# A change to a kernel

A Trainium2 kernel in Tile. Each change is traced through the code before it is run; then its result is given, and at the end why.

## The inputs

From the reference program:

~~~python
D_MODEL = 1024
BATCH = 1
SEQ = 256
DEPTH = 2
FOX_HEADS = 8
FOX_HEAD_DIM = 64
FOX_WIDTH = FOX_HEADS * FOX_HEAD_DIM
MLA_HEADS = 8
MLA_NOPE_DIM = 64
MLA_ROPE_DIM = 32
MLA_V_DIM = 64
MLA_WIDTH = MLA_HEADS * MLA_V_DIM
D_MIX = FOX_WIDTH + MLA_WIDTH
Q_LORA_RANK = 256
KV_LORA_RANK = 128
ROPE_THETA = 10000.0
IN_WIDTH = 3 * FOX_WIDTH + FOX_HEADS + Q_LORA_RANK + KV_LORA_RANK + MLA_ROPE_DIM
Q_BLOCK = 128
N_GROUPS = 8
EXPERTS_PER_GROUP = 4
N_EXPERTS = N_GROUPS * EXPERTS_PER_GROUP
TOP_K_IN_GROUP = 2
D_EXPERT = 256
EXPERT_BLOCK = 128
NORM_EPS = 1e-6
MIX_WIDTH = D_MODEL // 2
RET_HEAD_DIM = 128
RET_HEADS = MIX_WIDTH // RET_HEAD_DIM
RET_CHUNK = 128
ROPE_BASE = 10000.0
RWKV_HEAD_DIM = 64
RWKV_HEADS = MIX_WIDTH // RWKV_HEAD_DIM
DECAY_LORA = 64
AAA_LORA = 64
GATE_LORA = 128
CONV_WIDTH = 3
N_BRANCHES = 3
RET_COLS = 4 * MIX_WIDTH
RWKV_COLS = 3 * MIX_WIDTH + DECAY_LORA + AAA_LORA + GATE_LORA
CONV_COLS = 3 * MIX_WIDTH
N_GROUPS_2 = 4
TOP_K = 2
def setup_inputs(seed=0):
    out = dict(first_inputs(seed))
    for name, value in second_inputs(seed + 1).items():
        if name != "x":
            out[name + "_2"] = value
    return out
def setup_inputs(seed=0):
    import zlib
    import numpy as np
    out = dict(_drawn_inputs(seed))
    spreads = {}
    factors = {'q_norm': 2.889,
     'norm1_g_2': 3.206,
     'norm2_g_2': 3.994,
     'final_norm_g_2': 8.601,
     'b_ada_2': 2.672,
     'b_gate_2': 8.0,
     'ret_gn_g_2': 8.0,
     'rwkv_k_k_2': 17.804,
     'rwkv_gn_g_2': 29.979,
     'b_router_group_2': 22.755,
     'b_router_expert_2': 7.081}
    for name, (base, spread) in spreads.items():
        noise = np.random.default_rng([zlib.crc32(name.encode()), seed]).standard_normal(out[name].shape)
        drawn = base * np.exp(spread * noise) if base else spread * noise
        out[name] = __import__('jax').numpy.asarray(drawn.astype(out[name].dtype))
    for name, factor in factors.items():
        out[name] = (out[name] * factor).astype(out[name].dtype)
    return out
~~~

## The kernel

This version passes the check below. Parts that the changes do not touch are left out, as marked.

~~~python
import math
from contextlib import ExitStack, contextmanager, nullcontext
import numpy as np
import concourse.bass as bass
import concourse.tile as tile
from concourse import mybir
from concourse.bass import ds
F32 = mybir.dt.float32
BF = mybir.dt.bfloat16
F32R = mybir.dt.float32r
I32 = mybir.dt.int32
AF = mybir.ActivationFunctionType
OP = mybir.AluOpType
AX = mybir.AxisListType
PSUM = bass.MemoryType.PSUM
S, D = 256, 1024
NE = 32
CAP = 32
# ... lines 19 to 25 stand in the diff
    for name, n in parts:
        table[name] = (off, n)
        off += n
    return table, off
CORE, NCORE = _cols([("ident", 128), ("tri_s", 128), ("iota", 32), ("iotam", 32), ("over", 8), ("m05", 16),
# ... lines 31 to 37 stand in the diff
ROT, NROT = _cols([("inv16", 16), ("inv64", 64)])
C2, NC2 = _cols([("msn", 128), ("msk", 128), ("msl", 64), ("b1t", 64), ("b1l", 64), ("eye", 64), ("lev", 320),
                 ("sel2", 2), ("blk1", 128)])
def fill(table, n, values):
    c = np.zeros((128, n), np.float32)
# ... lines 43 to 46 left out
def consts1():
    p = np.arange(128)
    sel = np.zeros((128, 8))
    for h in range(8):
        sel[[h, 8 + h, 16 + h], h] = 1.0
    return fill(C1, NC1, dict(tri_i=p[:, None] <= p[None, :],
                              cmask=np.where(p[None, :] > p[:, None], -BIG, 0.0),
                              sel24=sel))
def consts2():
    p = np.arange(128)
    r, c = (p % 64)[:, None], np.arange(64)[None, :]
    lev = [(r // m % 2 == 1) & (c // m == r // m - 1) for m in (2, 4, 8, 16, 32)]
    blk = (p[:, None] // 64 == p[None, :] // 64)
    return fill(C2, NC2, dict(msn=np.concatenate([r < c, -1.0 * (r <= c)], 1), msk=np.concatenate([r < c, r <= c], 1),
                              msl=c < r, b1t=(r % 2 == 0) & (c == r + 1), b1l=(r % 2 == 1) & (c == r - 1), eye=r == c,
                              lev=np.concatenate(lev, 1), sel2=blk[:, ::64], blk1=blk))
def decay_consts():
    j, i = np.arange(128)[:, None], np.arange(256)[None, :]
    rel = i - j
    out = np.zeros((128, 4, 256), np.float64)
    for h in range(4):
        out[:, h] = np.where(rel >= 0, np.exp(math.log1p(-2.0 ** (-5.0 - h)) * np.maximum(rel, 0)), 0.0) * 128 ** -0.5
    return out.astype(np.float32).reshape(128, 1024)
def rot_consts():
    f = lambda n: (np.float32(10000.0) ** (-np.arange(n, dtype=np.float32) / np.float32(n)))[None, :]
    return fill(ROT, NROT, dict(inv16=f(16), inv64=f(64)))
def core_consts():
    p = np.arange(128)
    return fill(CORE, NCORE, dict(ident=np.eye(128), tri_s=p[:, None] < p[None, :], iota=np.arange(32)[None, :],
                                  iotam=np.arange(32)[None, :] - 64, over=32.0 * np.arange(1, 9)[None, :],
                                  m05=-0.5, fold=(p[:, None] % 32 == np.arange(12)[None, :]), one=1.0, eps=EPS))
# ... lines 78 to 86 left out
def lay(w):
    return w.reshape(-1, 128, w.shape[1]).transpose(1, 0, 2).reshape(-1)
def pack_wu(uq, ukv):
    q = uq.reshape(2, 2, 128, 8, 96)
    kv = ukv.reshape(2, 128, 8, 128)
# ... lines 92 to 97 stand in the diff
        self.engine, self.seq, self.next, self.head = engine, [], 0, 0
        self.pools, self.live, self.held = {}, {}, []
    def ring(self, name, pool, cap):
        self.pools[name] = (pool, cap)
# ... lines 102 to 104 left out
    def pump(self):
        while self.next < len(self.seq):
            rings, parts = self.seq[self.next]
            ring = next((r for r in rings if r in self.pools and self.live[r] < self.pools[r][1]), None)
            if ring is None:
                return
            t = self.pools[ring][0].tile([128, 4096], F32, tag="w" + ring, name="w" + ring)
            for dst, src in parts:
                with self.tc.issue_after(self.last.ins) if self.last is not None else nullcontext():
                    self.last = self.engine.dma_start(dst(t), src)
# ... lines 115 to 127 left out
class Kernel:
    def __init__(self, ctx, tc, a, out):
        self.ctx, self.tc, self.nc, self.a, self.out = ctx, tc, tc.nc, a, out
        nc = self.nc
        g = self.glob = ctx.enter_context(tc.tile_pool(name="glob", bufs=1, reuse_waits="tile"))
        self.st = Stream(tc, nc.sync)
        self.offset = {}
        self.nsplit, self.wbufs = 0, 2
        self.H = g.tile([128, 2, D], F32, name="H")
        for t in range(2):
            nc.sync.dma_start(self.H[:, t], a["x"][128 * t:128 * t + 128])
        self.core = g.tile([128, NCORE], F32, name="core")
        nc.sync.dma_start(self.core, a["core"])
        self.tri_bf = g.tile([128, 128], BF, name="tri_bf")
        nc.vector.tensor_copy(self.tri_bf, self.c("tri_s"))
        self.ident_bf = g.tile([128, 128], BF, name="ident_bf")
        nc.vector.tensor_copy(self.ident_bf, self.c("ident"))
        self.ones_bf = g.tile([128, 128], BF, name="ones_bf")
        nc.vector.memset(self.ones_bf, 1.0)
        self.ident = self.c("ident")
        self.logits = g.tile([128, 2, 40], F32, name="logits")
        self.rstd = g.tile([128, 2], F32, name="rstd2")
    def ring(self, ctx, name, cap, pump=True, side=None):
        pool = ctx.enter_context(self.tc.tile_pool(name="ring" + name, bufs=cap, reuse_waits="tile", side=side))
# ... lines 152 to 156 left out
    def hold_pool(self, ctx, name):
        self.hold = name
        ctx.callback(lambda: self.st.pools.pop(name))
        return ctx.enter_context(self.tc.tile_pool(name="hold" + name, bufs=1, reuse_waits="tile"))
# ... lines 161 to 167 left out
    def split(self, pool, src, shape, tags=("wh", "wl"), pool_every=0):
# ... lines 169 to 210 left out
    def split_n(self, pool, w, kk, n):
# ... lines 212 to 214 left out
        src = w[:, 2 * kk:2 * kk + 2, :n]
# ... lines 216 to 223 left out
        nc.vector.tensor_tensor(lo, src, hi.bitcast(F32), op=OP.subtract)
        return [(hi[:, c], lo[:, c]) for c in range(4)]
    def out_proj(self, pool, psum, work, mg, gate_row, part, tag="t5", bufs=4):
# ... lines 227 to 257 left out
    def route_start(self, sb, psum, tag, wr, npart, bufs=1):
# ... lines 259 to 292 left out
    def normed(self, sb, work, psum, flat, hold, gain, shift=None):
        nc = self.nc
        r = self.row_rstd(sb, [flat("junk"), flat("junk")])
        dg = work.tile([128, 2, 128], F32, name="dg", tag="t5", bufs=3)
        self.norm_diag = nc.vector.tensor_tensor(dg, self.ident[:, None, :].to_broadcast([128, 2, 128]),
                                r[:, :, None].to_broadcast([128, 2, 128]), op=OP.mult)
        hs = hold.tile([128, 4, 4, 256], F32R, name="hT", tag="w" + self.hold)
        hi, lo = (hs[:, 0], hs[:, 2]), (hs[:, 1], hs[:, 3])
        out = []
        for kk in range(4):
            p = psum[kk % len(psum)].tile([128, 2, 2, 128], F32, name="pT", tag="mm")
            for i in range(2):
                for t in range(2):
                    k = 2 * kk + i
                    nc.tensor.matmul(p[:, i, t], lhsT=self.H[:, t, 128 * k:128 * k + 128], rhs=dg[:, t], start=True,
                                     stop=True)
            for i in range(2):
                k = 2 * kk + i
                h, l = hi[k // 4][:, k % 4], lo[k // 4][:, k % 4]
                src, g = p[:, i].rearrange("p t s -> p (t s)"), gain[:, k:k + 1]
                if shift is None:
                    self.norm_act = nc.scalar.activation(h, src, AF.Copy, scale=g)
                    self.norm_dve = nc.vector.scalar_tensor_tensor(l, src, g, h.bitcast(F32), op0=OP.mult, op1=OP.subtract)
                else:
                    b = shift[:, k:k + 1]
                    nc.scalar.activation(h, src, AF.Identity, scale=g, bias=b)
                    f = work.tile([128, 256], F32, name="hf", tag="shm")
                    if i:
                        nc.scalar.activation(f, src, AF.Identity, scale=g, bias=b)
                    else:
                        nc.vector.tensor_scalar(f, src, g, b, op0=OP.mult, op1=OP.add)
                    nc.vector.tensor_tensor(l, f, h.bitcast(F32), op=OP.subtract)
                out.append((h, l))
        return out
    def add_moe_loads(self, blk, l, rings):
        gu, dn = self.a[f"gu{blk}_{l}"], self.a[f"dn{blk}_{l}"]
        whole = lambda t: t
        if blk == 1:
            for p in range(NE // 2):
# ... lines 332 to 337 left out
                cut = 2 if p == NE // 2 - 1 else 1
# ... lines 339 to 351 left out
    def add_tiles(self, name, widths, rings):
        o = self.offset.get(name, 0)
        for n in widths:
            src = self.a[name][o:o + 128 * n].rearrange("(p x) -> p x", p=128)
# ... lines 356 to 362 left out
    def rotary_tables(self, blk, name, n, out):
# ... lines 364 to 367 left out
        with self.tc.tile_pool(name="rott", bufs=1, reuse_waits="tile") as sb:
# ... lines 369 to 407 left out
    def ada(self, sc, z, bias, mod, work, psum):
# ... lines 409 to 417 left out
        part = work.tile([128, 512], F32, name="adapart", tag="t5", bufs=3)
        nc.scalar.copy(part, pa)
        pc = psum.tile([128, 4, 12], F32, name="padac", tag="ad", bufs=1)
        for i in range(4):
            nc.tensor.matmul(pc[:, i], lhsT=part[:, 128 * i:128 * i + 128], rhs=self.c("fold"), start=True, stop=True)
        mv, bv = (x.rearrange("p (c i) -> p c i", i=4) for x in (mod, bias))
        nc.vector.tensor_tensor(mv, pc.rearrange("p i c -> p c i"), bv, op=OP.add)
    def row_of(self, psum, dst, col, tag="mm"):
        nc = self.nc
        for c in range(2):
            p = psum.tile([128, 4, 128], F32, name="prow", tag=tag)
            for i in range(4):
                k = 4 * c + i
                nc.tensor.matmul(p[:, i], lhsT=col[:, k:k + 1].to_broadcast([128, 128]), rhs=self.ident, start=True,
                                 stop=True)
# ... lines 433 to 439 stand in the diff
            early = ExitStack()
            eslots = early.enter_context(tc.tile_pool(name="m2e", bufs=nslot["s"], reuse_waits="tile", side="right"))
            sb = ctx.enter_context(tc.tile_pool(name="m2", bufs=1, reuse_waits="tile"))
            work = ctx.enter_context(tc.tile_pool(name="m2w", bufs=2, reuse_waits="tile"))
            psum = ctx.enter_context(tc.tile_pool(name="m2p", bufs=4, space=PSUM, reuse_waits="tile"))
            flat = lambda name, dt=F32, tag="s": (eslots if tag == "s" else slots).tile([128, 1024], dt, name=name, tag=tag,
                                                                                        bufs=nslot[tag])
            dflat = lambda name, dt=F32: flat(name, dt, "d")
            feat = lambda name, tag="s": flat(name, F32, tag).rearrange("p (c s) -> p c s", c=4)
# ... lines 449 to 461 stand in the diff
            nc.scalar.dma_start(cst, self.a["c2"])
            cv = lambda name: cst[:, C2[name][0]:C2[name][0] + C2[name][1]]
# ... lines 464 to 481 stand in the diff
            tproj = lambda w: self.tok_units(work, psum, w, 512, hT)
            def shifted(dst, w, c, mc):
                p = fproj(w, c)
                m = work.tile([128, 256], F32, name="shm", tag="shm")
                nc.scalar.activation(m, p, AF.Copy, scale=pv("mu")[:, mc:mc + 1])
# ... lines 487 to 504 left out
            def gates(br):
                gt = [feat("gt", "d"), feat("gt", "d")]
                for hc in range(2):
                    w = next_w()
                    for c in range(4):
                        b = pv("b_gate")[:, 8 * br + 4 * hc + c:8 * br + 4 * hc + c + 1]
# ... lines 511 to 534 left out
            def dense():
# ... lines 536 to 623 left out
                for c in range(4):
                    p = ch([128, 256], "pyr")
                    for t in range(2):
                        nc.tensor.transpose(p[:, 128 * t:128 * t + 128], ro[:, t, 128 * c:128 * c + 128], self.ident)
                    nc.vector.tensor_scalar(yr[:, c], p, pv("ret_gn")[:, c:c + 1], None, op0=OP.mult)
# ... lines 629 to 632 left out
                self.open_hold(hold)
# ... lines 634 to 641 left out
            wa = carve([128, 256])
            gd = sb.tile([128, 256], F32, name="gd")
            shifted(wa, w, 0, 12)
            shifted(gd, w, 1, 13)
            self.st.done()
            nc.scalar.activation(gd, gd, AF.Sigmoid)
            nc.scalar.activation(wa[:64], wa[:64], AF.Tanh)
            def project(name, m0, tag="s"):
                dst = feat(name, tag)
                w = next_w()
                for c in range(4):
                    shifted(dst[:, c], w, c, m0 + c)
# ... lines 654 to 659 stand in the diff
                cc = slice(128 * c, 128 * c + 128)
                p = ch([128, 256], "plw")
                nc.tensor.matmul(p, lhsT=wal[:64, cc], rhs=wa[:64], start=True, stop=True)
                nc.scalar.activation(lw[:, c], p, AF.Sigmoid, bias=pv("w0")[:, c:c + 1])
                p = ch([128, 256], "pla")
                nc.tensor.matmul(p, lhsT=wal[64:, cc], rhs=wa[64:], start=True, stop=True)
                nc.scalar.activation(a_[:, c], p, AF.Sigmoid, bias=pv("a0")[:, c:c + 1])
# ... lines 667 to 673 left out
            for c in range(4):
                nc.vector.tensor_scalar(kk[:, c], k_[:, c], pv("k_k")[:, c:c + 1], None, op0=OP.mult)
            nc.scalar.activation(sq, kk, AF.Square)
            pn = ch([128, 2, 8], "pn")
            for t in range(2):
# ... lines 679 to 687 stand in the diff
            nc.vector.scalar_tensor_tensor(k_, sq, 1.0, k_, op0=OP.add, op1=OP.mult)
            kt = k_
            r_ = project("r", 0)
            pk = ch([8, 2, 128], "pk")
            for t in range(2):
                nc.tensor.transpose(pk[:, t], kr[:, t], self.ident)
            v_ = project("v", 8, "t")
            krT = carve([8, 256])
            nc.vector.tensor_copy(krT, pk.rearrange("p t s -> p (t s)"))
            for c in range(4):
                p = ch([128, 256], "pkr")
                for i in range(2):
                    h = 2 * c + i
                    nc.tensor.matmul(p[64 * i:64 * i + 64], lhsT=self.ident[:8, h:h + 1].to_broadcast([8, 64]), rhs=krT,
# ... lines 702 to 718 left out
            for c in range(4):
                nc.vector.scalar_tensor_tensor(r_[:, c], r_[:, c], pv("r_k")[:, c:c + 1], kt[:, c], op0=OP.mult,
# ... lines 721 to 736 left out
            NA, MB, X, Y = ([None] * 2 for _ in range(4))
# ... lines 738 to 814 left out
            for q in range(4):
# ... lines 816 to 820 left out
                def acc(p, lhs, rhs, first):
# ... lines 822 to 824 left out
                kr = lambda k: lambda c: KRv[c // 2][:, c % 2, q, k]
# ... lines 826 to 861 left out
                nc.tensor.matmul(p, lhsT=pv("g_lora")[:, 128 * c:128 * c + 128], rhs=gd, start=True, stop=True)
# ... lines 863 to 870 left out
            part = lambda c: self.route_part(psum, "ch", 2, flat("rT", F32, "t"), junk, 4 * c, 4)
            self.out_proj(work, psum, work, ms, g1, part, bufs=3)
            self.route_end(sb, row)
    def mixer1(self, l, prm, cst, bf, cs, nslot, hold, early, filler):
        nc, tc = self.nc, self.tc
        pv = lambda name: prm[:, P1[name][0]:P1[name][0] + P1[name][1]]
        cos, sin = cs
        with ExitStack() as ctx:
            slots = ctx.enter_context(tc.tile_pool(name="m1s", bufs=nslot, reuse_waits="tile"))
            sb = ctx.enter_context(tc.tile_pool(name="m1", bufs=1, reuse_waits="tile"))
            work = ctx.enter_context(tc.tile_pool(name="m1w", bufs=2, reuse_waits="tile"))
            flat = lambda name, dt=F32: slots.tile([128, 1024], dt, name=name, tag="s")
            feat = lambda name: flat(name).rearrange("p (c s) -> p c s", c=4)
            tokm = lambda name: flat(name).rearrange("p (t d) -> p t d", t=2)
            att = ctx.enter_context(tc.tile_pool(name="m1r", bufs=2, space=PSUM, reuse_waits="tile"))
            first = ExitStack()
            psum = first.enter_context(tc.tile_pool(name="m1p", bufs=2, space=PSUM, reuse_waits="tile"))
            tri, ones, cmask, sel = cst
            hT = self.normed(sb, work, [psum, att], flat, hold, pv("attn_norm"))
# ... lines 890 to 905 left out
            wr = pv("router").rearrange("p (k c) -> p k c", k=8)
# ... lines 907 to 922 left out
            for i in range(3):
                part = d3[:, :, 8 * i:8 * i + 8]
# ... lines 925 to 972 left out
            qn, kn, mv = feat("qn"), feat("kn"), tokm("mv")
# ... lines 974 to 984 left out
            for t in range(2):
                hh = slice(8 * t, 8 * t + 8)
# ... lines 987 to 1075 left out
            psum = ctx.enter_context(tc.tile_pool(name="m1q", bufs=2, space=PSUM, reuse_waits="tile"))
# ... lines 1077 to 1085 left out
            acc = [[psum.tile([128, 512], F32, name=f"acc{t}{c}", bufs=1) for c in range(2)] for t in range(2)]
# ... lines 1087 to 1110 left out
    def routing(self, blk, sb, small, psum):
# ... lines 1112 to 1133 left out
        gs = small.tile([128, 2], F32, name="gs")
        nc.vector.tensor_reduce(gs, ge, axis=AX.X, op=OP.add)
# ... lines 1136 to 1153 left out
        nc.vector.scalar_tensor_tensor(den, e2, 1.0, gs, op0=OP.add, op1=OP.mult)
# ... lines 1155 to 1158 left out
        G = sb.tile([128, 2, NE], F32, name="G")
        nc.vector.tensor_tensor(o1, o1, g1[:, :, None].to_broadcast([128, 2, NE]), op=OP.mult)
        nc.vector.tensor_tensor(o2, o2, g2[:, :, None].to_broadcast([128, 2, NE]), op=OP.mult)
        nc.vector.tensor_tensor(G, o1, o2, op=OP.add)
# ... lines 1163 to 1166 left out
        posm = sb.tile([128, 2, NE], F32, name="posm")
        nc.vector.scalar_tensor_tensor(posm, pp, 1.0, A, op0=OP.add, op1=OP.mult)
        nc.vector.tensor_scalar(posm, posm, -1.0, None, op0=OP.add)
# ... lines 1170 to 1172 left out
        cnt = small.tile([NE, 1], F32, name="cnt")
        nc.vector.tensor_copy(cnt, pc)
        nb = small.tile([NE, 8], F32, name="nb")
        nc.vector.tensor_scalar(nb, self.c("over")[:NE], cnt, None, op0=OP.is_lt)
        nblk = sb.tile([NE, 1], F32, name="nblk")
        nc.vector.tensor_reduce(nblk, nb, axis=AX.X, op=OP.add)
        nblk_bf = sb.tile([NE, 1], BF, name="nblk_bf")
        nc.vector.tensor_copy(nblk_bf, nblk)
        pn = psum.tile([1, 1], F32, name="pn", tag="tr")
        nc.tensor.matmul(pn, lhsT=nblk_bf, rhs=self.ones_bf[:NE, 0:1], start=True, stop=True)
        novf = sb.tile([1, 1], I32, name="novf")
        nc.vector.tensor_copy(novf, pn)
        return G, posm, nblk, nblk_bf, novf
    def gather(self, psum, xg, disp, gain, shift, w):
        nc = self.nc
        for half in range(2):
            p = psum.tile([128, 4, w], F32, name="pg", tag="ga")
            for i in range(4):
                k = 4 * half + i
                for t in range(2):
                    nc.tensor.matmul(p[:, i], lhsT=self.H[:, t, 128 * k:128 * k + 128], rhs=disp[:, t],
                                     start=t == 0, stop=t == 1)
            for i in range(4):
                k = 4 * half + i
                nc.scalar.activation(xg[:, k], p[:, i], AF.Identity, scale=gain[:, k:k + 1],
# ... lines 1198 to 1212 stand in the diff
        with ExitStack() as ctx:
            ringb = self.ring(ctx, "b", nring)
# ... lines 1215 to 1223 stand in the diff
            state = {}
            gate_row = None
            def prepare(q):
                disp = work.tile([128, 2, 4, CAP], BF, name="disp")
# ... lines 1228 to 1242 stand in the diff
                for t in range(2):
                    nc.tensor.transpose(pt[:, t], gd[:, t].rearrange("p e s -> p (e s)"), self.ident)
                P = work.tile([128, 2, 128], F32, name="P")
                nc.scalar.copy(P, pt)
                for c in range(2):
                    for t in range(2):
                        nc.tensor.matmul(acc[2 * t + c], lhsT=P[:, t], rhs=Y[:, 512 * c:512 * c + 512],
                                         start=q == 0, stop=q == NE // 4 - 1, skip_group_check=True)
            prepare(0)
            def project(u, gus):
                q, i = divmod(u, per)
                xg = state[q][0]
                pgu = psum.tile([128, 256], F32, name="pgu", tag="gu")
                if blk == 1:
                    gv = [g.rearrange("p (k j c) -> p k j c", k=8, j=2) for g in gus]
                    for k in range(8):
                        for ab in range(2):
                            for j in range(2):
                                r, e = 32 * (2 * ab + j), 2 * i + ab
                                nc.tensor.matmul(pgu[r:r + 32], lhsT=xg[:, k, 32 * e:32 * e + 32], rhs=gv[ab][:, k, j],
                                                 start=k == 0, stop=k == 7)
                else:
                    gv = [g.rearrange("p (k j c) -> p k j c", k=4, j=4) for g in gus]
                    for k in range(8):
                        for j in range(4):
                            nc.tensor.matmul(pgu[32 * j:32 * j + 32], lhsT=xg[:, k, 32 * i:32 * i + 32],
                                             rhs=gv[k // 4][:, k % 4, j], start=k == 0, stop=k == 7)
                return pgu
            def down(u, dn, pgu):
                q, i = divmod(u, per)
                Y = state[q][2]
                es = [2 * i, 2 * i + 1] if blk == 1 else [i]
                hT = self.hidden(work, psum, pgu)
                nj = 2 if blk == 1 else 4
                dv = dn.rearrange("p (a j c) -> p a j c", a=len(es), j=nj)
                pd = psum.tile([128, 2, 256], F32, name="pd", tag="pd")
                for ab, e in enumerate(es):
                    for jj in range(nj):
                        for jo in range(4):
                            c0 = 32 * (nj * ab + jj)
                            nc.tensor.matmul(pd[32 * jo:32 * jo + 32, ab], lhsT=hT[:, c0:c0 + 32],
# ... lines 1284 to 1287 left out
                for ab, e in enumerate(es):
                    for jo in range(4):
                        dst, src = Y[32 * e:32 * e + 32, 256 * jo:256 * jo + 256], pd[32 * jo:32 * jo + 32, ab]
                        nc.vector.tensor_copy(dst, src)
            for u in range(units - 1):
                q, i = divmod(u, per)
                if u == per:
                    tables = self.overflow_tables(sb, work, psum, G, posm, nblk, nblk_bf)
                gus = [self.st.get() for _ in range(2)]
                dn = self.st.get()
                pgu = project(u, gus)
# ... lines 1299 to 1306 stand in the diff
            def last():
                down(units - 1, dn, project(units - 1, gus))
                combine(NE // 4 - 1)
            def fetch(b):
                return self.overflow_fetch(blk, l, sb, work, psum, ringb, tables, gain, shift, b)
            gus = [self.st.get() for _ in range(2)]
            dn = self.st.get()
            nv = nc.values_load(novf[0:1, 0:1], min_val=0, max_val=NOV - 1)
            with tc.If(nv > 0) as over:
                fetched = fetch(None)
                last()
                self.overflow_block(blk, work, psum, acc, fetched)
                with tc.If(nv > 1):
                    with tc.For_i(1, nv, 1) as b:
                        self.overflow_block(blk, work, psum, acc, fetch(b))
            with over.Else():
# ... lines 1323 to 1338 stand in the diff
        nc = self.nc
        iota = self.c("iota")
        ps = psum.tile([NE, 1], F32, name="pst", tag="tr")
        nc.tensor.matmul(ps, lhsT=self.tri_bf[:NE, :NE], rhs=nblk_bf, start=True, stop=True)
# ... lines 1343 to 1347 left out
        nc.vector.tensor_scalar(hit, rel, nblk, None, op0=OP.is_lt)
# ... lines 1349 to 1369 left out
        for t in range(2):
            pt = psum.tile([NE, 2, 128], F32, name="ptg", tag="tr")
            nc.tensor.transpose(pt[:, 0], posm[:, t], self.ident)
            nc.tensor.transpose(pt[:, 1], G[:, t], self.ident)
# ... lines 1374 to 1377 left out
        for t in range(2):
# ... lines 1379 to 1381 left out
            nc.vector.scalar_tensor_tensor(ptab[:, t], base, -float(CAP), pt[:, 0], op0=OP.mult, op1=OP.add)
            nc.vector.tensor_copy(gtab[:, t], pt[:, 1])
        return eid, ptab, gtab
    def overflow_fetch(self, blk, l, sb, work, psum, ringb, tables, gain, shift, b):
# ... lines 1386 to 1388 left out
        sl = slice(0, 1) if b is None else ds(b, 1)
# ... lines 1390 to 1396 left out
        gu, dn = self.a[f"gu{blk}_{l}"], self.a[f"dn{blk}_{l}"]
        tiles = []
        if blk == 1:
# ... lines 1400 to 1410 left out
            nc.sync.dma_start(d, dn[ds(ev, 1)].rearrange("a p x -> p (a x)"))
        disp = sb.tile([128, 2, CAP], F32, name="odisp")
        nc.vector.tensor_tensor(disp, iota[:, None, :].to_broadcast([128, 2, CAP]),
                                pcol.to_broadcast([128, 2, CAP]), op=OP.is_equal)
# ... lines 1415 to 1421 stand in the diff
            nc.tensor.transpose(pt[:, t], gdo[:, t], self.ident)
        P = work.tile([128, 2, 128], F32, name="P")[:CAP]
        nc.scalar.copy(P, pt)
        return tiles, d, xo, P
# ... lines 1426 to 1432 stand in the diff
            w = tiles[0] if blk == 1 else tiles[k // 4]
            kw = 8 if blk == 1 else 4
            wv = w.rearrange("p (k j c) -> p k j c", k=kw, j=nj)
            for j in range(nj):
# ... lines 1437 to 1449 stand in the diff
        for jj in range(nj):
            for jo in range(4):
                nc.tensor.matmul(pd[32 * jo:32 * jo + 32], lhsT=hT[:, 32 * jj:32 * jj + 32],
                                 rhs=dv[:, jj, 256 * jo:256 * jo + 256], start=jj == 0,
                                 stop=jj == nj - 1)
        for jo in range(4):
            nc.vector.tensor_copy(Yo[:, 256 * jo:256 * jo + 256], pd[32 * jo:32 * jo + 32])
        for c in range(2):
            for t in range(2):
                nc.tensor.matmul(acc[2 * t + c], lhsT=P[:, t], rhs=Yo[:, 512 * c:512 * c + 512],
                                 start=False, stop=True, skip_group_check=True)
    def final_norm(self, gain, last):
        nc, tc = self.nc, self.tc
        with tc.tile_pool(name="fin", bufs=1, reuse_waits="tile") as sb:
            row = sb.tile([128, D], F32, name="frow")
            nc.scalar.dma_start(row, gain.to_broadcast([128, D]))
            ss = sb.tile([128, 2], F32, name="ss")
            gained = []
            for t in range(2):
                junk = sb.tile([128, D], F32, name=f"fx{t}")
                nc.scalar.activation(junk, self.H[:, t], AF.Square, accum_out=ss[:, t:t + 1])
                gained.append(sb.tile([128, D], F32, name=f"fg{t}"))
                nc.vector.tensor_tensor(gained[t], self.H[:, t], row, op=OP.mult)
            ms = sb.tile([128, 2], F32, name="ms")
            nc.vector.tensor_scalar(ms, ss, 1.0 / D, EPS, op0=OP.mult, op1=OP.add)
# ... lines 1475 to 1481 left out
    def run(self):
# ... lines 1483 to 1494 left out
        with ExitStack() as ctx:
            prms = ctx.enter_context(tc.tile_pool(name="prm1", bufs=1, reuse_waits="tile"))
# ... lines 1497 to 1502 left out
            small = {}
            for name, n in (("b_ada", 96), ("cvec", 8)):
                small[name] = prms.tile([128, n], F32, name=name)
                early.append((small[name], a[name]))
            self.cvec = small["cvec"]
            prm1 = []
            for l in range(2):
                prm1.append(prms.tile([128, NP1], F32, name=f"prm1{l}"))
                (early.append if l else lambda x: nc.sync.dma_start(*x))((prm1[l], a["prm1"][l]))
            c1 = prms.tile([128, NC1], F32, name="c1")
            nc.sync.dma_start(c1, a["c1"])
            self.st.seq[0][1].extend((lambda t, d=d: d, src) for d, src in early)
            cv = lambda name: c1[:, C1[name][0]:C1[name][0] + C1[name][1]]
            cmask = prms.tile([128, 128], BF, name="cmask")
            nc.gpsimd.tensor_copy(cmask, cv("cmask"))
            sel = prms.tile([24, 8], BF, name="sel24")
            nc.gpsimd.tensor_copy(sel, cv("sel24")[:24])
            cst = (cv("tri_i"), self.c("one").to_broadcast([128, 128]), cmask, sel)
            self.ring(ctx, "a", RINGS["a"])
            for l in range(2):
                prm = prm1[l]
# ... lines 1524 to 1527 left out
                def filler(w, p):
# ... lines 1529 to 1532 left out
                    self.ada(sc, z, small["b_ada"][:, 48 * l:48 * l + 48], mods[l], w, p)
                o = P1["ffn_norm"][0]
                with ExitStack() as held:
                    hold = self.hold_pool(held, "pq"[l])
                    self.mixer1(l, prm, cst, rows[:, l, :8], cs1, RINGS["s1"], hold, early, filler)
                    self.moe(1, l, prm[:, o:o + 8], None, None, RINGS["b1"])
# ... lines 1539 to 1547 stand in the diff
                o = P2["norm2"][0]
                nc.vector.scalar_tensor_tensor(gs2, mod[:, 32:40], 1.0, prm[:, o:o + 8], op0=OP.add, op1=OP.mult)
                hold = self.hold_pool(held, "rs"[l])
                spare = held.enter_context(tc.tile_pool(name="spare", bufs=2, reuse_waits="tile"))
                held.callback(lambda name="xy"[l]: self.st.pools.pop(name))
                self.mixer2(l, prm, mod, cs2, RINGS["s2"], hold, spare, "xy"[l], lambda: self.ring(held, "ef"[l], RINGS["e"], side="right"),
                            gs2, rows[:, l, 8:])
                self.moe(2, l, gs2, mod[:, 24:32], mod[:, 40:48], RINGS["b2"])
                held.close()
            self.final_norm(a["fin2"], True)
def _feat(v):
    return v.reshape(-1, 128).T
def _pack(inp):
    x = {n: np.ascontiguousarray(v) for n, v in inp.items()}
    o = dict(core=core_consts(), c1=consts1(), c2=consts2(), decay=decay_consts(), rot=rot_consts(),
             x=x["x"].reshape(S, D), pos1=x["positions"].reshape(1, S), pos2=x["positions_2"].reshape(1, S),
             cvec=np.ascontiguousarray(_feat(x["c_2"])), fin1=x["final_norm"].reshape(1, D),
             fin2=x["final_norm_g_2"].reshape(1, D))
    wu = pack_wu(x["w_uq"], x["w_ukv"])
    o["b_ada"] = np.concatenate([_feat(x["b_ada_2"][l]) for l in range(2)], 1)
# ... lines 1568 to 1573 stand in the diff
    def router(g, e, l):
        w = np.concatenate([g[l], e[l]], 1)
        return w.reshape(8, 128, -1).transpose(1, 0, 2).reshape(128, -1)
    for l in range(2):
        o[f"wm1_{l}"] = np.concatenate([lay(x["w_in"][l][:, c0:c1]) for c0, c1 in IN1] + [wu[l].reshape(-1)]
                                       + [lay(x["w_o"][l][512 * c:512 * c + 512]) for c in range(2)])
        o[f"wada_{l}"] = np.concatenate([lay(x["w_ada_2"][l][:, 512 * c:512 * c + 512]) for c in range(12)])
        o[f"wm2_{l}"] = np.concatenate([lay(x[n][l][c] if n == "w_branch_2" else x[n][l][:, c[0]:c[1]])
                                        for n, c, _ in mixer2_tiles()])
        for name, src in (("attn_norm", "attn_norm"), ("q_norm", "q_norm"), ("kv_norm", "kv_norm"),
                          ("fox_out", "fox_out_norm"), ("mla_out", "mla_out_norm"), ("ffn_norm", "ffn_norm")):
            put(prm1, P1, l, name, _feat(x[src][l]))
        put(prm1, P1, l, "router", router(x["w_group"], x["w_router"], l))
# ... lines 1587 to 1603 stand in the diff
    from concourse.bass_utils import run_bass_kernel_spmd
    nc = bacc.Bacc("TRN2", target_bir_lowering=False, num_devices=1)
    arrays, aps = {}, {}
    for name, v in _pack({n: np.asarray(v) for n, v in inputs.items()}).items():
        arrays[f"in_{name}"] = v
        aps[name] = nc.dram_tensor(f"in_{name}", v.shape, mybir.dt.from_np(v.dtype), kind="ExternalInput").ap()
    out = nc.dram_tensor("out", (1, S, D), F32, kind="ExternalOutput").ap()
    with tile.TileContext(nc, schedule_with_timeline_sim=True) as tc:
        with ExitStack() as ctx:
# ... lines 1613 to 1615 left out
~~~

## The check

Each version is built for the chip and then run in the instruction-level simulator with its race detector on. The run must end, and the outputs must be finite and agree with the reference within bounds. A version can fail by a data race, a semaphore race, a deadlock, NaN or inf, wrong values, a read of memory that it has not written, or a refusal by the build. The simulator fills memory that was never written with NaN and refuses most reads of bytes that still belong to an earlier tile. Tile gives a tile its slot at its first write; tiles of one tag take their slots in the order in which the code first writes them, while other ready work may be reordered; a deadlock over slots is found when the kernel is built.

## Change 1, to the kernel above

~~~diff
--- before.py
+++ after.py
@@ -19,7 +19,7 @@
 NOV = 16
 BIG = 1e30
 EPS = 1e-6
-RINGS = dict(a=3, c=3, b1=3, b2=2, s1=8, e=2, s2=dict(s=8, d=6, t=3))
+RINGS = dict(a=3, c=3, b1=3, b2=3, s1=8, e=2, s2=dict(s=8, d=6, t=3))
 MOE = {1: dict(ng=8, epg=4), 2: dict(ng=4, epg=8)}
 def _cols(parts):
     off, table = 0, {}
@@ -31,7 +31,8 @@
                      ("fold", 12), ("one", 1), ("eps", 1)])
 P1, NP1 = _cols([("attn_norm", 8), ("q_norm", 2), ("kv_norm", 1), ("fox_out", 4), ("mla_out", 4), ("ffn_norm", 8),
                  ("router", 8 * 40)])
-P2, NP2 = _cols([("norm1", 8), ("norm2", 8), ("b_gate", 24), ("ret_gn", 4), ("mu", 14), ("w0", 4),
+P2, NP2 = _cols([("norm1", 8), ("norm2", 8)])
+M2, NM2 = _cols([("b_gate", 24), ("ret_gn", 4), ("mu", 14), ("w0", 4),
                  ("a0", 4), ("k_k", 4), ("k_a", 4), ("r_k", 4), ("gn", 4), ("conv", 12), ("router", 8 * 36),
                  ("wa_lora", 512), ("g_lora", 512)])
 C1, NC1 = _cols([("tri_i", 128), ("cmask", 128), ("sel24", 8)])
@@ -92,6 +93,17 @@
     q = np.concatenate([q[..., :64].reshape(2, 2, 128, 512), q[..., 64:].reshape(2, 2, 128, 256)], axis=-1)
     q = q.transpose(0, 2, 1, 3).reshape(2, 128, 1536)
     return np.concatenate([q, kv[..., :64].reshape(2, 128, 512), kv[..., 64:].reshape(2, 128, 512)], axis=-1)
+class Carve:
+    def __init__(self, block):
+        self.block, self.used = block, 0
+    def tile(self, shape, dt=F32, name=None):
+        n, size = int(np.prod(shape[1:])), 2 if dt == BF else 1
+        v = self.block[:shape[0], self.used:self.used + -(-n // size)]
+        self.used += -(-n // size)
+        if dt == BF:
+            v = v.bitcast(BF)[:, :n]
+        names = "abc"[:len(shape) - 1]
+        return v.rearrange(f"p ({' '.join(names)}) -> p {' '.join(names)}", **dict(zip(names, shape[1:])))
 class Stream:
     def __init__(self, tc, engine):
         self.tc, self.last = tc, None
@@ -433,7 +445,7 @@
             nc.scalar.copy(dst[:, 512 * c:512 * c + 512], p.rearrange("p a b -> p (a b)"))
     def mixer2(self, l, prm, mod, cs, nslot, hold, spare, spare_ring, late_ring, gs2, row):
         nc, tc = self.nc, self.tc
-        pv = lambda name: prm[:, P2[name][0]:P2[name][0] + P2[name][1]]
+        norm1 = prm[:, P2["norm1"][0]:P2["norm1"][0] + 8]
         cos, sin = cs
         with ExitStack() as ctx:
             slots = ctx.enter_context(tc.tile_pool(name="m2s", bufs=1, reuse_waits="tile"))
@@ -449,13 +461,11 @@
             tokm = lambda name, tag="s": flat(name, F32, tag).rearrange("p (t d) -> p t d", t=2)
             t5 = lambda shape, name: work.tile(shape, F32, name=name, tag="t5", bufs=3)
             ch = lambda shape, name: psum.tile(shape, F32, name=name, tag="ch", bufs=2)
+            par = sb.tile([128, NM2], F32, name="par")
+            nc.scalar.dma_start(par, self.a["mix2"][l])
+            pv = lambda name: par[:, M2[name][0]:M2[name][0] + M2[name][1]]
             xa, xb = (spare.tile([128, 4096], F32, name=n, tag="w" + spare_ring) for n in ("xa", "xb"))
-            cut = [0]
-            def carve(shape):
-                n, o = int(np.prod(shape[1:])), cut[0]
-                cut[0] += n
-                v = xa[:shape[0], o:o + n]
-                return v if len(shape) == 2 else v.rearrange("p (a b) -> p a b", a=shape[1])
+            carve = Carve(xa).tile
             xslot = lambda i: xb[:, 1024 * i:1024 * i + 1024]
             xfeat = lambda i: xslot(i).rearrange("p (c s) -> p c s", c=4)
             cst = carve([128, NC2])
@@ -464,18 +474,11 @@
             smask = carve([128, 256])
             nc.gpsimd.memset(smask, 1.0)
             nc.gpsimd.memset(smask.rearrange("p (c s) -> p c s", s=64)[:, :, 0:1], 0.0)
-            wr = pv("router").rearrange("p (k c) -> p k c", k=8)
-            pw = ch([128, 36], "pshift")
-            for k in range(8):
-                nc.tensor.matmul(pw, lhsT=mod[:, 24 + k:25 + k].to_broadcast([128, 128]), rhs=wr[:, k], start=k == 0,
-                                 stop=k == 7)
-            nc.vector.tensor_tensor(row, row, pw, op=OP.add)
-            nc.vector.tensor_tensor(wr, wr, gs2[:, :, None].to_broadcast([128, 8, 36]), op=OP.mult)
             gs = sb.tile([128, 8], F32, name="gs")
-            nc.vector.scalar_tensor_tensor(gs, mod[:, 8:16], 1.0, pv("norm1"), op0=OP.add, op1=OP.mult)
+            nc.vector.scalar_tensor_tensor(gs, mod[:, 8:16], 1.0, norm1, op0=OP.add, op1=OP.mult)
+            hT = self.normed(sb, work, [psum], flat, hold, gs, mod[:, 0:8])
             mu1 = sb.tile([128, 14], F32, name="mu1")
             nc.vector.tensor_scalar(mu1, pv("mu"), -1.0, 1.0, op0=OP.mult, op1=OP.add)
-            hT = self.normed(sb, work, [psum], flat, hold, gs, mod[:, 0:8])
             def next_w(n=512, k=8):
                 return self.st.get()[:, :k * n].rearrange("p (k c) -> p k c", k=k)
             fproj = lambda w, c: self.feat_proj(work, psum, w, c, hT)
@@ -654,6 +657,13 @@
                 self.st.done()
                 return dst
             k_ = project("k", 4)
+            wr = pv("router").rearrange("p (k c) -> p k c", k=8)
+            pw = ch([128, 36], "pshift")
+            for k in range(8):
+                nc.tensor.matmul(pw, lhsT=mod[:, 24 + k:25 + k].to_broadcast([128, 128]), rhs=wr[:, k], start=k == 0,
+                                 stop=k == 7)
+            nc.vector.tensor_tensor(row, row, pw, op=OP.add)
+            nc.vector.tensor_tensor(wr, wr, gs2[:, :, None].to_broadcast([128, 8, 36]), op=OP.mult)
             wal = pv("wa_lora")
             lw, a_ = xfeat(2), feat("a")
             for c in range(4):
@@ -679,9 +689,9 @@
                 for c in range(4):
                     nc.tensor.matmul(pn[:, t, 2 * c:2 * c + 2], lhsT=sq[:, c, 128 * t:128 * t + 128], rhs=cv("sel2"),
                                      start=True, stop=True)
-            kn = sb.tile([128, 2, 8], F32, name="kn")
+            kn = carve([128, 2, 8])
             nc.vector.tensor_scalar(kn, pn, 1e-12, None, op0=OP.max)
-            kr = sb.tile([128, 2, 8], F32, name="kr")
+            kr = carve([128, 2, 8])
             self.rsqrt(sb, kr.rearrange("p t h -> p (t h)"), kn.rearrange("p t h -> p (t h)"), 16)
             for c in range(4):
                 nc.vector.tensor_scalar(sq[:, c], a_[:, c], -1.0, pv("k_a")[:, c:c + 1], op0=OP.add, op1=OP.mult)
@@ -1198,15 +1208,13 @@
                                      bias=0.0 if shift is None else shift[:, k:k + 1])
     def hidden(self, work, psum, pgu):
         nc = self.nc
-        hs = work.tile([128, 128], F32, name="hs")
+        hs = work.tile([128, 128], F32, name="hs", bufs=1)
         nc.scalar.activation(hs, pgu[:, :128], AF.Silu)
-        hh = work.tile([128, 128], F32, name="hh")
-        nc.vector.tensor_tensor(hh, hs, pgu[:, 128:], op=OP.mult)
+        nc.vector.tensor_tensor(hs, hs, pgu[:, 128:], op=OP.mult)
         ph = psum.tile([128, 128], F32, name="ph", tag="tr")
-        nc.tensor.transpose(ph, hh, self.ident)
-        hT = work.tile([128, 128], F32, name="hT")
-        nc.vector.tensor_copy(hT, ph)
-        return hT
+        nc.tensor.transpose(ph, hs, self.ident)
+        nc.vector.tensor_copy(hs, ph)
+        return hs
     def moe(self, blk, l, gain, shift, gate_col, nring):
         nc, tc = self.nc, self.tc
         iota = self.c("iota")
@@ -1215,9 +1223,8 @@
             sb = ctx.enter_context(tc.tile_pool(name="moe", bufs=1, reuse_waits="tile"))
             work = ctx.enter_context(tc.tile_pool(name="moew", bufs=2, reuse_waits="tile"))
             psum = ctx.enter_context(tc.tile_pool(name="moep", bufs=1, space=PSUM, reuse_waits="tile"))
-            with ExitStack() as c2:
-                small = c2.enter_context(tc.tile_pool(name="moes", bufs=1, reuse_waits="tile"))
-                G, posm, nblk, nblk_bf, novf = self.routing(blk, sb, small, psum)
+            small = Carve(work.tile([128, D], F32, name="small", tag="Y"))
+            G, posm, nblk, nblk_bf, novf = self.routing(blk, sb, small, psum)
             acc = [psum.tile([128, 512], F32, name=f"acc{j}", tag=f"acc{j}") for j in range(4)]
             units = NE // 2 if blk == 1 else NE
             per = 2 if blk == 1 else 4
@@ -1228,15 +1235,17 @@
                 nc.vector.tensor_tensor(disp, iota[:, None, None, :].to_broadcast([128, 2, 4, CAP]),
                                         posm[:, :, 4 * q:4 * q + 4, None].to_broadcast([128, 2, 4, CAP]),
                                         op=OP.is_equal)
-                gd = work.tile([128, 2, 4, CAP], F32, name="gd")
-                nc.gpsimd.tensor_tensor(gd, disp, G[:, :, 4 * q:4 * q + 4, None].to_broadcast([128, 2, 4, CAP]),
-                                        op=OP.mult)
-                pick = work.tile([128, 2, 4 * CAP], F32, name="pick")
+                pick = work.tile([128, 2, 4 * CAP], F32, name="pick", bufs=1)
                 nc.vector.tensor_tensor(pick, disp.rearrange("p t e s -> p t (e s)"),
                                         self.rstd[:, :, None].to_broadcast([128, 2, 4 * CAP]), op=OP.mult)
-                xg = work.tile([128, 8, 128], F32, name="xg")
+                xg = work.tile([128, 8, 128], F32, name="xg", bufs=1)
                 self.gather(psum, xg, pick, gain, shift, 128)
-                state[q] = (xg, gd, work.tile([128, D], F32, name="Y"))
+                state[q] = [xg, disp, work.tile([128, D], F32, name="Y")]
+            def weigh(q):
+                gd = work.tile([128, 2, 4, CAP], F32, name="gd", bufs=1)
+                nc.gpsimd.tensor_tensor(gd, state[q][1], G[:, :, 4 * q:4 * q + 4, None].to_broadcast([128, 2, 4, CAP]),
+                                        op=OP.mult)
+                state[q][1] = gd
             def combine(q):
                 xg, gd, Y = state[q]
                 pt = psum.tile([128, 2, 128], F32, name="pt", tag="tr")
@@ -1299,8 +1308,10 @@
                 if i == 0 and q > 0:
                     combine(q - 1)
                 if i == per - 1:
+                    weigh(q)
                     prepare(q + 1)
                 down(u, dn, pgu)
+            weigh(NE // 4 - 1)
             if gate_col is not None:
                 gate_row = work.tile([128, D], F32, name="gate_row", tag="Y")
                 self.row_of(psum, gate_row, gate_col, tag="ga")
@@ -1323,16 +1334,18 @@
                 last()
             self.st.last = None
             self.st.done(3)
+            spare = [work.tile([128, D], F32, name="ygate", tag=g, bufs=b) for g, b in (("xg", 1), ("Y", 2))]
             for c in range(2):
                 for t in range(2):
-                    self.add_out(work, acc[2 * t + c], t, c, gate_row, tag="xg")
-    def add_out(self, work, p, t, c, gate_row, tag="ygate", bufs=2):
+                    self.add_out(work, acc[2 * t + c], t, c, gate_row, part=spare[t])
+    def add_out(self, work, p, t, c, gate_row, tag="ygate", bufs=2, part=None):
         nc = self.nc
         h = self.H[:, t, 512 * c:512 * c + 512]
         if gate_row is None:
             nc.vector.tensor_tensor(h, h, p, op=OP.add)
         else:
-            y = work.tile([128, 512], F32, name="ygate", tag=tag, bufs=bufs)
+            y = part[:, 512 * c:512 * c + 512] if part is not None else work.tile([128, 512], F32, name="ygate", tag=tag,
+                                                                                   bufs=bufs)
             nc.vector.tensor_tensor(y, p, gate_row[:, 512 * c:512 * c + 512], op=OP.mult)
             (nc.vector if t or tag == "t5" else nc.gpsimd).tensor_tensor(h, h, y, op=OP.add)
     def overflow_tables(self, ov, work, psum, G, posm, nblk, nblk_bf):
@@ -1415,7 +1428,7 @@
         gdo = sb.tile([128, 2, CAP], F32, name="gdo")
         nc.vector.tensor_tensor(gdo, disp, gcol.to_broadcast([128, 2, CAP]), op=OP.mult)
         nc.vector.tensor_tensor(disp, disp, self.rstd[:, :, None].to_broadcast([128, 2, CAP]), op=OP.mult)
-        xo = work.tile([128, 8, CAP], F32, name="xo", tag="pick")
+        xo = work.tile([128, 8, CAP], F32, name="xo", tag="pick", bufs=1)
         self.gather(psum, xo, disp, gain, shift, CAP)
         pt = psum.tile([CAP, 2, 128], F32, name="pto", tag="tr")
         for t in range(2):
@@ -1426,7 +1439,7 @@
     def overflow_block(self, blk, work, psum, acc, fetched):
         nc = self.nc
         tiles, d, xo, P = fetched
-        Yo = work.tile([128, D], F32, name="Yo", tag="xg")[:CAP]
+        Yo = work.tile([128, D], F32, name="Yo", tag="xg", bufs=1)[:CAP]
         nj = 2 if blk == 1 else 4
         pgu = psum.tile([128, 256], F32, name="pgu", tag="gu")
         for k in range(8):
@@ -1437,13 +1450,12 @@
                 nc.tensor.matmul(pgu[32 * j:32 * j + 32], lhsT=xo[:, k], rhs=wv[:, k % kw, j],
                                  start=k == 0, stop=k == 7)
         hp = 32 * nj
-        hs = work.tile([128, 128], F32, name="hs")
+        hs = work.tile([128, 128], F32, name="hs", bufs=1)
         nc.scalar.activation(hs[:hp], pgu[:hp, :128], AF.Silu)
-        hh = work.tile([128, 128], F32, name="hh")
-        nc.vector.tensor_tensor(hh[:hp], hs[:hp], pgu[:hp, 128:], op=OP.mult)
+        nc.vector.tensor_tensor(hs[:hp], hs[:hp], pgu[:hp, 128:], op=OP.mult)
         ph = psum.tile([128, 128], F32, name="ph", tag="tr")
-        nc.tensor.transpose(ph[:, :hp], hh[:hp], self.ident[:hp, :hp])
-        hT = work.tile([128, 128], F32, name="hT")
+        nc.tensor.transpose(ph[:, :hp], hs[:hp], self.ident[:hp, :hp])
+        hT = work.tile([128, 128], F32, name="hs", bufs=1)
         nc.vector.tensor_copy(hT[:, :hp], ph[:, :hp])
         pd = psum.tile([128, 256], F32, name="pd", tag="pd")
         dv = d[:, :nj * 1024].rearrange("p (j c) -> p j c", j=nj)
@@ -1539,9 +1551,10 @@
             self.final_norm(a["fin1"], False)
         with ExitStack() as ctx:
             prms = ctx.enter_context(tc.tile_pool(name="prm2", bufs=1, reuse_waits="tile"))
+            prm2 = prms.tile([128, 2, NP2], F32, name="prm2")
+            nc.scalar.dma_start(prm2, a["prm2"].rearrange("p (l n) -> p l n", l=2))
             for l in range(2):
-                prm = prms.tile([128, NP2], F32, name="prm2")
-                nc.scalar.dma_start(prm, a["prm2"][l])
+                prm = prm2[:, l]
                 mod = mods[l]
                 held = ExitStack()
                 gs2 = prms.tile([128, 8], F32, name="gs2")
@@ -1568,6 +1581,7 @@
     o["rows"] = np.concatenate([np.concatenate([x["b_f"][l], x["b_router_group_2"][l], x["b_router_expert_2"][l]])
                                 for l in range(2)]).reshape(1, 88)
     prm1, prm2 = np.zeros((2, 128, NP1), np.float32), np.zeros((2, 128, NP2), np.float32)
+    mix2 = np.zeros((2, 128, NM2), np.float32)
     def put(dst, table, l, name, v):
         c, n = table[name]
         dst[l, :, c:c + n] = v
@@ -1587,17 +1601,17 @@
         for name, src in (("norm1", "norm1_g"), ("norm2", "norm2_g"), ("b_gate", "b_gate"), ("ret_gn", "ret_gn_g"),
                           ("mu", "rwkv_mu"), ("w0", "rwkv_w0"), ("a0", "rwkv_a0"), ("k_k", "rwkv_k_k"),
                           ("k_a", "rwkv_k_a"), ("r_k", "rwkv_r_k"), ("gn", "rwkv_gn_g"), ("conv", "conv_w")):
-            put(prm2, P2, l, name, _feat(x[src + "_2"][l]))
-        put(prm2, P2, l, "router", router(x["w_router_group_2"], x["w_router_expert_2"], l))
-        put(prm2, P2, l, "wa_lora", np.concatenate([x["rwkv_w_lora_2"][l], x["rwkv_a_lora_2"][l]], 0))
-        put(prm2, P2, l, "g_lora", x["rwkv_g_lora_2"][l])
+            put(*((prm2, P2) if name in P2 else (mix2, M2)), l, name, _feat(x[src + "_2"][l]))
+        put(mix2, M2, l, "router", router(x["w_router_group_2"], x["w_router_expert_2"], l))
+        put(mix2, M2, l, "wa_lora", np.concatenate([x["rwkv_w_lora_2"][l], x["rwkv_a_lora_2"][l]], 0))
+        put(mix2, M2, l, "g_lora", x["rwkv_g_lora_2"][l])
         g, u = x["w_gate"][l].reshape(NE, 8, 128, 2, 128), x["w_up"][l].reshape(NE, 8, 128, 2, 128)
         o[f"gu1_{l}"] = np.stack([g, u], 4).transpose(0, 2, 1, 3, 4, 5).reshape(NE, 128, 4096)
         o[f"dn1_{l}"] = x["w_down"][l].reshape(NE, 2, 128, D).transpose(0, 2, 1, 3).reshape(NE, 128, 2048)
         g, u = (x[n][l].reshape(NE, 2, 4, 128, 4, 128) for n in ("w_exp_gate_2", "w_exp_up_2"))
         o[f"gu2_{l}"] = np.stack([g, u], 5).transpose(0, 1, 3, 2, 4, 5, 6).reshape(NE, 2, 128, 4096)
         o[f"dn2_{l}"] = x["w_exp_down_2"][l].reshape(NE, 4, 128, D).transpose(0, 2, 1, 3).reshape(NE, 128, 4096)
-    o["prm1"], o["prm2"] = prm1, prm2
+    o["prm1"], o["prm2"], o["mix2"] = prm1, prm2.transpose(1, 0, 2).reshape(128, -1), mix2
     return {n: np.ascontiguousarray(v) for n, v in o.items()}
 def kernel(**inputs):
     import concourse.bacc as bacc
~~~

### Trace

1. The hunks in order.
- `RINGS` b2 goes 2→3.
- `P2` shrinks to norm1 and norm2, and `M2` takes the rest.
- Class `Carve` is new.
- mixer2: `par` in pool m2 is loaded from `mix2`, `carve` becomes `Carve(xa).tile`, the router scaling moves after `project("k", 4)`, `mu1` moves after `normed`, and `kn`/`kr` go into xa.
- `hidden` uses one `hs` buffer in place.
- moe: `small` is carved from a Y-tag tile; `pick`, `xg` and `gd` have bufs=1; `weigh` is split off.
- The tail uses `spare` tiles in tags xg and Y. Overflow uses `xo`, `Yo` and `hs` with bufs=1.
- run loads one `prm2` tile for both layers. `_pack` builds `mix2` and a transposed `prm2`.

2. Host layout. NP2 = 16. `prm2.transpose(1, 0, 2).reshape(128, -1)` turns (2,128,16) into (128,32), layer-major within a row. The load is `rearrange("p (l n) -> p l n", l=2)` into `[128, 2, 16]`, and `prm2[:, l]` gives layer l. `o = P2["norm2"][0]` = 8, so `prm[:, 8:16]` is norm2. NM2 = 24+4+14+6·4+12+288+1024 = 1390; `mix2[l]` is (128,1390), equal to `par`. `put(*((prm2, P2) if name in P2 else (mix2, M2)), ...)` routes norm1 and norm2 to prm2 and the other ten to mix2. Router and both loras go to mix2 explicitly. Every M2 column is filled.

3. Does anything read `par` under a missing name? The printed `pv` uses are mu, b_gate, ret_gn, w0, a0, k_k, k_a, r_k, router, wa_lora and g_lora, all in M2. norm1 is read through `norm1`. `par` is written by `nc.scalar.dma_start` before any of them, and Tile makes the semaphores.

4. Is the moved router scaling late for a reader? `row` and `wr` are needed by the router product. The printed uses, `self.route_part(psum, "ch", 2, ...)` and `self.route_end(sb, row)`, come at the end of mixer2, well after `k_`. The scaling is in place on `par`, but each layer reloads it. `gs2` and `mod` are not changed meanwhile. Lines 487 to 650 are partly left out, so an earlier user of `wr` cannot be excluded; none is printed. `pw` takes a "ch" slot and is read once, by the add, so it frees.

5. Carve arithmetic. For `[128, 2, 8]`, n = 16, the view is 16 columns, names "ab", split to `p a b`. For `[NE, 1]`, one column on 32 partitions, "p (a) -> p a". For bf16, ceil(n/2) words are bitcast and cut to n. Starts are 4-byte aligned. kn and kr add 32 columns to xa. Known use is NC2 = 962, smask 256, wa 256 and krT 256: 1730, plus 32, of 4096. Other carves are left out. `kr.rearrange("p t h -> p (t h)")` merges contiguous dims. The lifetime question on xa: krT and the constants in it are used later than kr, so xa is live anyway.

6. The `small` carve. The printed calls are `small.tile([128, 2], F32, name="gs")`, `cnt` and `nb`, which fit the signature `(shape, dt, name)`. The others are left out. The results G, posm, nblk, nblk_bf and novf come from `sb`, so nothing of `small` outlives routing in the printed lines. The 1024 columns hold sixteen 64-column tiles.

7. Tag Y, two slots. First writes in order: small (slot 0), Y0 (slot 1), Y1, ..., Y7, gate_row, spare[1]. Y1 needs small freed: routing has ended. Y2 needs Y0 freed by `combine(0)`, called at i == 0 of q = 1, before Y2 is written in q = 2. Block 2: `combine(6)` comes at u = 28, before Y7's first write in `down(28)`; gate_row then takes Y6's slot. Y7 is read by `combine(7)` inside `last()`, in both branches. spare[1] follows Y7's release while gate_row stays live. That makes two live at most, so no cycle.

8. xg with one buffer. At i == per-1 the code runs `pgu = project(u, gus)`, then `prepare(q + 1)`, then `down`. project(u) is the last reader of xg(q), so xg(q+1) can be written. Does `down` read xg? It takes `state[q][2]` only. The last unit: block 2, u = 27 prepares q = 7; u = 31 in `last()` reads xg(7); `Yo` (tag xg) is first written in `overflow_block`, after `last()`. Each Yo is read by its own four matmuls and frees before the next trip. spare[0] follows.

9. pick/xo. pick(7) ends in its own gather. `xo` from `fetch(None)` lives until `overflow_block`; `fetch(b)` comes after that block. One slot suffices. Both are 256 columns.

10. gd and disp. `weigh(q)` precedes `prepare(q+1)`; gd(q) is read by `combine(q)` at the next u. weigh(1) needs combine(0) past: yes. Last: weigh(7) after the loop needs combine(6), done at u = 28 (u = 14 in block 1). disp has two slots: disp(q+1) coexists with none unreleased but q. `state[q]` is now a list, so `state[q][1] = gd` is legal, and combine unpacks gd. The gpsimd operands are all SBUF, as its PSUM ban requires.

11. hs in place. Silu writes hs, the multiply reads hs and one PSUM input, the transpose reads hs into ph, and the copy overwrites hs. Could that copy land before the transpose has read? It reads ph, the transpose's own output, so it waits for it; same-engine accesses are also tracked on the tile. The next `hidden` waits for the pd matmuls, which do not depend on it. In overflow, hT is a second tile of tag hs: the old one's last reader is the transpose that precedes hT's first write. For block 1, hp = 64, and the matmuls read hT columns 0–63, all written.

12. Tail: `y = part[:, 512 * c:512 * c + 512]` gives disjoint halves for each c and a separate tile for each t. GpSimd reads y and h in SBUF only. In block 1 gate_row is None and the two spare tiles are never written; a slot is given at first write, so they demand none.

13. Ring b2 = 3. An extra slot loosens the fetch; `overflow_fetch` before `last()` may wait for the last unit's weights, but `last()` needs nothing from the fetch. Lines 1400 to 1410 are left out.

14. Space. The ring adds 16384 bytes in moe 2. Savings there: prm2 5624−128 = 5496, xg 4096, pick 1024, gd 1024, hs/hh/hT 2560, together 14200 without the removed pool `moes`. Before the removed `moes` is taken off, net growth is 2184 bytes. The mixer: par 5560 + prm2 128 − 5624 − kn/kr 128 = −64. The total cannot be formed, since pools of run and glob are partly left out. The sizes look matched to a limit, and this stays the open risk.

15. Weighing. No printed line gives a race, stale read or slot cycle. The riskiest new access is the single-buffer xg rewritten by `prepare(q + 1)`; `pgu = project(u, gus)` standing before it closes that. The remaining doubt is a build refusal over space, or an unseen `small.tile` call. The forecast is a pass.

Verdict before the run: it passes the check (chance of passing: 75 in 100).

### Result

The version deadlocked.

~~~text
DeadlockException: Deadlock detected!
Tile Yo_3288 (needed by I-3322, InstTensorCopy from kernel.py::1468) is waiting for a slot of tag 'xg' of pool 'moew' (bufs=1); all of that tag's slots are held by xg_2999.
If the tiles on a line above must be live at the same time, raise bufs= for their tag or give some of them another tag.
  line 1625, in kernel: with tile.TileContext(nc, schedule_with_timeline_sim=True) as tc:
~~~

## Trying a fix

`Yo_3288`, first written by the copy in `overflow_block` (line 1468), waits for the only slot of tag 'xg' in `moew`, held by `xg_2999`. That is likely the last `xg`. `last()` is traced in both arms of `tc.If(nv > 0)`, and its `project` reads that tile. A release depends on all accessors, so the `Else` reader keeps the slot past the If arm, where `Yo` needs it. The line `xg = work.tile(..., bufs=1)` removed the second slot. As a new tile, `Yo` needs a slot that is not held by a tile that both arms read. Tag Y has two slots: the last `Y` holds one, and only `gate_row` takes the other in block 2. Writing `gate_row` after the arms frees it without new bytes. `pick` and `hs` have no tile spanning the arms.

~~~diff
--- before.py
+++ after.py
@@ -1313,7 +1313,4 @@
                 down(u, dn, pgu)
             weigh(NE // 4 - 1)
-            if gate_col is not None:
-                gate_row = work.tile([128, D], F32, name="gate_row", tag="Y")
-                self.row_of(psum, gate_row, gate_col, tag="ga")
             def last():
                 down(units - 1, dn, project(units - 1, gus))
@@ -1335,4 +1332,7 @@
             self.st.last = None
             self.st.done(3)
+            if gate_col is not None:
+                gate_row = work.tile([128, D], F32, name="gate_row", tag="Y")
+                self.row_of(psum, gate_row, gate_col, tag="ga")
             spare = [work.tile([128, D], F32, name="ygate", tag=g, bufs=b) for g, b in (("xg", 1), ("Y", 2))]
             for c in range(2):
@@ -1440,5 +1440,5 @@
         nc = self.nc
         tiles, d, xo, P = fetched
-        Yo = work.tile([128, D], F32, name="Yo", tag="xg", bufs=1)[:CAP]
+        Yo = work.tile([128, D], F32, name="Yo", tag="Y")[:CAP]
         nj = 2 if blk == 1 else 4
         pgu = psum.tile([128, 256], F32, name="pgu", tag="gu")
~~~

Inside the If arm the last `Y` holds one Y slot and `Yo` finds the other, freed by `combine(NE // 4 - 2)`; each later `Yo` reuses it. After both arms, `gate_row` and `spare[1]` fill the two Y slots, and `spare[0]` takes `xg`. No bytes are added to `moew`. What remains is the ring in block 2, whose left-out load and fetch lines could hide a second slot cycle, and the SBUF total. A pass is more likely than not. Chance of passing: 77 in 100.

The patched version passed the check.

The run confirms that both Tile arms now build and that the outputs agree; the patched version was not run on a chip. The patch cures the fault and keeps the single `xg` buffer. It gives up the early build of `gate_row`: in block 2 `row_of` now follows both arms and can no longer be interleaved with the work before the If. No run tested either half of the patch alone.

## Why change 1 failed

The Tile description makes a tile's release depend on all its accessors, and schedules an If block as a discrete unit. A reader traced in the Else arm therefore cannot free a slot for a first write inside the If arm. Before the change `work` gave tag `xg` its default two buffers, so `Yo` took the one that the last gather tile did not hold.

On a chip. The build stops while the instructions are being ordered, so no program exists and nothing reaches a chip.

The trace in hindsight. Step 8 went wrong. It said that Yo "is first written in `overflow_block`, after `last()`" and took that order as proof that xg was free. It checked only the If arm and assumed that the copy of `last()` traced there was the tile's last reader. The printed lines `with over.Else():` and `last()` show a later one.

Step 7 had noted that Y7 is read by `combine(7)` "in both branches", but that fact was not carried to the tag whose buffer count had just dropped from two to one. Step 8's remark that each Yo frees before the next trip is beside the point, since the first Yo never gets a slot. Step 15 then named the wrong access as the riskiest: `prepare(q + 1)` after `project(u, gus)` is indeed closed, while the Yo write is not. Its statement that no printed line gives a slot cycle is false as well.

Step 13 reasoned in the same way about the ring. It let `overflow_fetch` wait for the last unit's weights, but `gus` and `dn` are obtained before the If and read by both copies of `last()`, so such a wait inside the If arm could not end. The message does not report that wait, and the patched version passed with `b2=3`.

Step 9 holds: `pick` of the last group is read only before the If. Step 14's sums recount correctly, 14200 saved without `moes` against 16384 added, and the passing run removes its doubt about space, since the patch adds no bytes.

To carry over. When a change cuts a tag's buffers, list the readers of its live tiles in every arm of a Tile If/Else. A tile written before the If that the Else arm still reads keeps its slot through the If arm, so where such tiles hold all slots of a tag, no new tile of that tag can be first written there.
